# Transformer block with RMS norm, biased attention, gated convolution and feed-forward

A Trainium2 kernel in raw Bass, and a series of changes to it. Each change is traced through the code, then its result is given.

The kernel multiplies by the weights on the tensor engine in three passes over high and low weight parts, which the Pool engine splits from staged units with `straight`. Prompt attention runs 32 steps: `scores(t)` fills PSUM banks from 0 on, the vector engine biases each row block into `prow(t, h)`, the scalar engine exponentiates it, and the block is then scaled by `normalise` and transposed by `turn`. The fills listed in `FILLS` rotate through banks 4, 5 and 6 and are copied into `p_turn`, from which `values` accumulates into bank 7. Sample attention uses banks 0 to 2 and is threaded between the value jobs and the 36 convolution jobs, which use banks 3 to 7. Each engine has its own queue, and counting semaphores such as `job_done`, `s_kept`, `biased`, `normed` and `act_copied` order the queues against each other.

## The inputs

The reference program's inputs, by name, type and shape:

~~~text
x_prompt: float32 [1, 1024, 1024]
x_sample: float32 [8, 4, 1024]
state_attn_k: float32 [1, 8, 2048, 8, 64]
state_attn_v: float32 [1, 8, 2048, 8, 64]
state_conv: float32 [1, 8, 2, 512]
norm_mix_g: float32 [1, 1024]
w_in: float32 [1, 1024, 3072]
w_conv: float32 [1, 3, 512]
w_out: float32 [1, 1024, 1024]
norm_ffn_g: float32 [1, 1024]
w_gate: float32 [1, 1024, 2816]
w_up: float32 [1, 1024, 2816]
w_down: float32 [1, 2816, 1024]
norm_final_g: float32 [1024]
~~~

## The kernel

This version passes the check below. Parts that the changes do not touch are left out, as marked.

~~~python
from contextlib import ExitStack
import numpy as np
import concourse.bass as bass
from concourse import mybir
F32 = mybir.dt.float32
F32R = mybir.dt.float32r
I32 = mybir.dt.int32
I16 = mybir.dt.int16
ALU = mybir.AluOpType
ACT = mybir.ActivationFunctionType
AX = mybir.AxisListType
P = 128
D = 1024
KT = D // P
PROMPT = 1024
NB, NT = 8, 4
SAMP = NB * NT
TOK = PROMPT + SAMP
NC = 3
CH = TOK // NC
HEADS, HD = 8, 64
DA = HEADS * HD
PAST = 2048
FF = 2816
GROUPS = FF // (2 * P)
EPS = 1e-6
LN2, LN3 = float(np.log(2.0)), float(np.log(3.0))
MASKED = -1e30
SLOPE = [2.0 ** -(h + 1) for h in range(HEADS)]
FAR = 1536
KEYS = 4 * FAR // 16 + PAST - FAR
KBLK = KEYS // P
ROW = KEYS + SAMP
HALF = ROW // 2
QK_UNITS, V_UNITS, CONV_UNITS, OUT_UNITS, FFN_UNITS = 8, 4, 12, 8, 6 * GROUPS
UNITS = QK_UNITS + V_UNITS + CONV_UNITS + OUT_UNITS + FFN_UNITS
# ... lines 37 to 39 left out
RING = 3
STAGE = 2
QK_JOBS = QK_UNITS * NC
VT = PROMPT // P + 1
V_JOBS = 2 * VT
CONV_JOBS = CONV_UNITS * NC
IN_JOBS = QK_JOBS + V_JOBS + CONV_JOBS
def f32(ap):
    return ap.bitcast(F32)
def build(nc, xT, w, gains, taps, conv_state, state_k, state_v, yT, kT, v_out, conv_tail):
    with ExitStack() as ctx:
        def sb(name, shape, dt=F32):
            return ctx.enter_context(nc.sbuf_tensor(name, shape, dt))
        def sem(name):
            return ctx.enter_context(nc.semaphore(name))
        with nc.sbuf_tensor("late", [P, 2, KT, TOK], F32) as late:
# ... lines 56 to 63 left out
        with nc.sbuf_tensor("v_buf", [P, 2, 2048], F32) as v_buf:
# ... lines 65 to 67 left out
        out32 = sb("out32", [P, 4, CH])
        s_turn = sb("s_turn", [P, 8, P])
        work = sb("work", [P, 4244])
        age_i = sb("age_i", [P, 1024], I16)
# ... lines 72 to 77 left out
        gate_cell = sb("gate_cell", [P, 2])
        row_neg, row_sum, row_rec = (sb(n, [P, 8]) for n in ("row_neg", "row_sum", "row_rec"))
        k_s = sb("k_s", [P, 4, SAMP])
        v_s = sb("v_s", [SAMP, DA])
        q_blk = sb("q_blk", [P, 4, NB, NT * HEADS])
        row_i, row_f = sb("row_i", [P, 4], I32), sb("row_f", [P, 4])
        slope_i = sb("slope_i", [P, 1], I32)
# ... lines 85 to 111 left out
        s_row = out32[:, :, :].rearrange("p a t -> p (a t)")[:, 0:ROW]
        o_b = resid[:, 0:512]
        stack = [resid[:, 5376:8448], late[:, 1, 4:8, :].rearrange("p k t -> p (k t)")[:, 0:3072]]
        st_q = [s[:, 0:1024] for s in stack]
        st_k = [s[:, 1024:2048] for s in stack]
        st_v = [s[:, 2048:3072].rearrange("p (k e) -> p k e", k=KT) for s in stack]
        late_p = late[:, 0, 4:8, :].rearrange("p k t -> p (k t)")
        p_turn = [[v_buf[:, b, :].rearrange("p (k t) -> p k t", k=KT) for b in range(2)],
                  [late_p[:, 2048 * b:2048 * b + 2048].rearrange("p (k t) -> p k t", k=KT) for b in range(2)]]
        def prow(t, h):
            i = t % KT
            n = P * (i + 1)
            if i == 0:
                return out32[:, :, :].rearrange("p a t -> p (a t)")[:, 1024 + P * h:1024 + P * h + P]
            if i == 1:
                return s_turn[:, 2 * h:2 * h + 2, :].rearrange("p a t -> p (a t)")
            base, room = ((3840, 768), (0, 896), (1792, 1024))[(i - 2) % 3]
            return resid[:, base + room * h:base + room * h + n]
        ps = ctx.enter_context(nc.psum_tensor("ps", [P, 8, 512], F32))
        q_d = nc.dram_tensor("q_d", [4, P, TOK], F32).ap()
# ... lines 132 to 134 left out
        rows_stored = [sem(f"rows_stored{i}") for i in range(OUT_RING)]
        k_ld, v_ld = [sem("k_ld0"), sem("k_ld1")], [sem("v_ld0"), sem("v_ld1")]
        qk_in, v_in = [sem("qk_in0"), sem("qk_in1")], [sem("v_in0"), sem("v_in1")]
        x2_in = [sem(f"x2_in{k}") for k in range(KT)]
        y_out = sem("y_out")
        made = sem("made")
        w_split = sem("w_split")
        pool_chain = sem("pool_chain")
        pool_lo = sem("pool_lo")
        last_ss = sem("last_ss")
        conv_lo, q_zeroed = sem("conv_lo"), sem("q_zeroed")
        ss_done, ss_all = sem("ss_done"), sem("ss_all")
        job_done = sem("job_done")
        s_scored, s_turned, s_pv, s_chan = sem("s_scored"), sem("s_turned"), sem("s_pv"), sem("s_chan")
        scored, turned, pv_done = sem("scored"), sem("turned"), sem("pv_done")
        sq_done, root, hi_done = sem("sq_done"), sem("root"), sem("hi_done")
        job_copied, h_copied, conv_hi = sem("job_copied"), sem("h_copied"), sem("conv_hi")
        s_exped, s_copied = sem("s_exped"), sem("s_copied")
        exped, act_copied, mix_hi, v_kept = sem("exped"), sem("act_copied"), sem("mix_hi"), sem("v_kept")
        h_sq, silu_done, hid_hi = sem("h_sq"), sem("silu_done"), sem("hid_hi")
        dve_chain = sem("dve_chain")
        mean_sq, y_done, lo_done = sem("mean_sq"), sem("y_done"), sem("lo_done")
        kept, own_put = sem("kept"), sem("own_put")
        c_used, b_used, tail_done = sem("c_used"), sem("b_used"), sem("tail_done")
        tables_done = sem("tables_done")
        s_biased, s_weighed, s_kept, s_mixed = sem("s_biased"), sem("s_weighed"), sem("s_kept"), sem("s_mixed")
        biased, rec_done, normed = sem("biased"), sem("rec_done"), sem("normed")
        dve_copied, mix_lo = sem("dve_copied"), sem("mix_lo")
        h_done, h_ss = sem("h_done"), sem("h_ss")
        hidden, hid_lo, added = sem("hidden"), sem("hid_lo"), sem("added")
        block = ctx.enter_context(nc.Block())
        def norm_slot(which, i):
            return sq6[i % 6] if which == 0 else out32[:, 2 + i % 2, :]
        def cols(c):
            return slice(CH * c, CH * (c + 1))
        def fill_tiles(f):
            t, h, k0, nk = FILLS[f]
            return (p_turn[h][t // 2 % 2][:, k0:k0 + nk, P * (t % 2):P * (t % 2) + P],
                    ps[:, 4 + f % 3, 0:P * nk].rearrange("p (k t) -> p k t", k=nk))
        @block.sync
        def _(sp):
            def unit(u, slot=None):
                if slot is not None or u >= STAGE:
                    sp.wait_ge(w_split, 2 * (u - STAGE) + 2)
                s = u % STAGE if slot is None else slot
                sp.dma_start(w_stage[:, s, :], w[u]).then_inc(w_in[s], 16)
# ... lines 181 to 188 left out
            def load_keys(m):
                b, hp = divmod(m, 4)
                if m >= 2:
                    sp.wait_ge(s_scored, m - 1)
                sp.dma_start(k_ring[m % 2][:, :, SAMP * (1 - b):SAMP * (1 - b) + KEYS],
                             state_k[hp, :, 4 * b:4 * b + 4, :]).then_inc(k_ld[m % 2], 16)
            def load_values(n):
                b, i = divmod(n, KBLK)
                if n >= 2:
                    sp.wait_ge(s_pv, n - 1)
                sp.dma_start(v_ring[n % 2], state_v[i, :, 4 * b:4 * b + 4, :]).then_inc(v_ld[n % 2], 16)
# ... lines 200 to 248 left out
            def load_queries_keys(g):
                sp.dma_start(st_q[g % 2], q_d[g, :, 0:PROMPT]).then_inc(qk_in[g % 2], 16)
                sp.dma_start(st_k[g % 2], kT[g, :, 0:PROMPT]).then_inc(qk_in[g % 2], 16)
            def load_pair_values(g):
                sp.dma_start(st_v[g % 2], v_out[0:PROMPT, P * g:P * g + P].rearrange("(k p) n -> p k n", p=P)
                             ).then_inc(v_in[g % 2], 16)
# ... lines 255 to 264 left out
            for g in (2, 3):
                unit(25 + g)
                sp.wait_ge(scored, KT * (g - 1))
                load_queries_keys(g)
                sp.wait_ge(pv_done, 4 * (g - 1))
                load_pair_values(g)
            sp.wait_ge(turned, fills_through(STEPS - 1))
            for k in range(KT):
                sp.dma_start(res[:, k, :], xT[:, k, :]).then_inc(x2_in[k], 16)
# ... lines 274 to 287 left out
        def _(pool):
            chain = Chain(pool, pool_chain)
            chain(pool.memset(ident[:, :], 0.0))
            pool.memset(ones[:, :], 1.0).then_inc(made, 1)
            chain(pool.affine_select(out=ident[:, :], in_=ident[:, :], compare_op=ALU.not_equal, fill=1.0,
                                     base=0, pattern=[[-1, P]], channel_multiplier=1))
            def split(u, slot, stage, arrived, released, hi=None, lo=None):
                pool.wait_ge(w_in[stage], arrived)
                if released is not None:
                    pool.wait_ge(job_done, released)
                    pool.tensor_tensor(gate_cell[:, 0:1], ones[:, 0:1], ones[:, 0:1], ALU.mult)
                hi, lo = (w_hi[:, slot, :], w_lo[:, slot, :]) if hi is None else (hi, lo)
                pool.tensor_copy(hi, w_stage[:, stage, :]).then_inc(w_split, 1)
                pool.wait_ge(w_split, 2 * u + 1)
                pool.tensor_tensor(lo, w_stage[:, stage, :], f32(hi), ALU.subtract).then_inc(w_split, 1)
            def straight(u):
                if u in (CONV0 - 1, UNITS - 1):
                    split(u, None, u % STAGE, 16 * (u // STAGE + 1), None, last_hi, last_lo)
                    return
                split(u, u % RING, u % STAGE, 16 * (u // STAGE + 1), jobs_through(u - RING) if u >= RING else None)
            straight(0)
            pool.iota(row_i[:, 0:1], pattern=[[0, 1]], base=0, channel_multiplier=1)
            pool.iota(col_i[:, :], pattern=[[1, 16]], base=0, channel_multiplier=0)
# ... lines 311 to 314 left out
            pool.iota(age_i[:, :], pattern=[[-1, 1024]], base=896, channel_multiplier=1).then_inc(made, 1)
            pool.memset(q_blk[:, :, :, :], 0.0).then_inc(q_zeroed, 1)
            straight(1)
            straight(2)
            for i in range(1, NC * KT, 2):
                c, k = divmod(i, KT)
                pool.wait_ge(hi_done, i + 1)
                pool.tensor_tensor(act_lo[:, k, cols(c)], norm_slot(0, i), f32(act_hi[:, k, cols(c)]),
                                   ALU.subtract).then_inc(pool_lo, 1)
            def conv_low(p):
                pool.wait_ge(conv_hi, p + 1)
                pool.tensor_tensor(pair_lo[:, p, :], acc_c, f32(pair_hi[:, p, :]), ALU.subtract).then_inc(conv_lo, 1)
            for u in range(3, OUT0 + 1):
                straight(u)
                if u >= CONV0 + 5 and (u - CONV0 - 5) % 3 == 0:
                    conv_low((u - CONV0 - 5) // 3)
            conv_low(3)
            pool.wait_ge(scored, KT)
            straight(OUT0 + 1)
            straight(OUT0 + 2)
            def hidden_low(it, u):
                g, half = lows_behind(u)
                if g is None:
                    return
                for i in range(NC * half, NC * half + NC):
                    f, c = divmod(i, NC)
                    pool.wait_ge(hid_hi, 12 * it + 6 * g + i + 1)
                    pool.tensor_tensor(pair_lo[:, 2 * (g % 2) + f, cols(c)], silu[:, f, cols(c)],
                                       f32(pair_hi[:, 2 * (g % 2) + f, cols(c)]), ALU.subtract).then_inc(hid_lo, 1)
            pool.wait_ge(pv_done, STEPS // 2)
            for u in range(OUT0 + 3, FFN0 + 16):
                straight(u)
                hidden_low(0, u)
            with pool.Fori(0, 4) as it:
                for s in range(12):
# ... lines 350 to 352 left out
                    hidden_low(it, u)
            straight(UNITS - 2)
            hidden_low(0, UNITS - 2)
            straight(UNITS - 1)
            for j, (n, c) in enumerate(LAST_ORDER):
                pool.wait_ge(h_sq, NC * KT + j + 1)
                if n == 0:
                    pool.tensor_copy(ssum[:, cols(c)], sq6[j % 6]).then_inc(last_ss, 1)
                else:
                    pool.wait_ge(last_ss, j)
                    pool.tensor_tensor(ssum[:, cols(c)], ssum[:, cols(c)], sq6[j % 6], ALU.add).then_inc(last_ss, 1)
        @block.tensor
        def _(pe):
            def unit_ready(u):
                pe.wait_ge(w_split, 2 * u + 2)
            def three_pass(out, unit_slot, k, wcols, rhs_hi, rhs_lo, first, last):
                hi, lo = w_hi[:, unit_slot, wcols], w_lo[:, unit_slot, wcols]
                pe.matmul(out, hi, rhs_hi, start=first, stop=False)
                pe.matmul(out, hi, rhs_lo, start=False, stop=False)
                return pe.matmul(out, lo, rhs_hi, start=False, stop=last)
            def tile_job(bank, c, slot):
                for k in range(KT):
                    mm = three_pass(ps[:, bank, 0:CH], slot, k, slice(P * k, P * k + P),
                                    act_hi[:, k, cols(c)], act_lo[:, k, cols(c)], k == 0, k == KT - 1)
                mm.then_inc(job_done, 1)
# ... lines 378 to 404 left out
            def sample_turn(b):
                first, own = SAMP * (1 - b), KEYS * b
                pe.wait_ge(s_exped, b + 1)
                for i in range(KBLK):
                    mm = pe.transpose(ps[:, i // 4, P * (i % 4):P * (i % 4) + P],
                                      s_row[:, first + P * i:first + P * i + P], ident[:, :])
                pe.transpose(ps[0:SAMP, 1, 384:512], s_row[:, own:own + SAMP], ident[:, :]).then_inc(s_turned, 1)
            def sample_own_values(b):
                pe.wait_ge(s_copied, 3 * b + 3)
                pe.wait_ge(v_kept, 2)
                if b:
                    pe.wait_ge(s_kept, 1)
                for j in range(4):
                    pe.matmul(ps[32 * j:32 * j + 32, 2, :], s_turn[0:SAMP, 7, 32 * j:32 * j + 32], v_s[:, :],
                              start=True, stop=False)
            def sample_values(n):
                b, i = divmod(n, KBLK)
                pe.wait_ge(v_ld[n % 2], 16 * (n // 2 + 1))
                for j in range(4):
                    mm = pe.matmul(ps[32 * j:32 * j + 32, 2, :], s_turn[:, i, 32 * j:32 * j + 32], v_ring[n % 2][:, j, :],
                                   start=False, stop=(i == KBLK - 1))
                mm.then_inc(s_pv, 1)
            def sample_channels(b):
                pe.wait_ge(s_weighed, b + 1)
                for n in range(4):
                    mm = pe.matmul(ps[:, 2, 16 * n:16 * n + 16], o_b[:, P * n:P * n + P], sel_t[:, :],
                                   start=True, stop=True)
                mm.then_inc(s_chan, 1)
            for i in range(V_JOBS):
# ... lines 434 to 448 left out
                if i in SCORES_BEHIND:
                    sample_scores(SCORES_BEHIND.index(i))
            def scores(t):
                g, i = divmod(t, KT)
                n = P * (i + 1)
                if i == 0:
                    pe.wait_ge(qk_in[g % 2], 32 * (g // 2 + 1))
                if t == 0:
                    pe.wait_ge(s_copied, 6)
                    pe.wait_ge(s_kept, 2)
                if t == 4:
                    pe.wait_ge(b_used, 12)
                if t:
                    pe.wait_ge(biased, 2 * t)
                for half in range(1 if n <= 512 else 2):
                    width = min(n - 512 * half, 512)
                    for h in range(2):
                        r = slice(HD * h, HD * h + HD)
                        mm = pe.matmul(ps[:, 2 * h + half, 0:width], st_q[g % 2][r, P * i:P * i + P],
                                       st_k[g % 2][r, 512 * half:512 * half + width], start=True, stop=True)
                mm.then_inc(scored, 1)
            def turn(t):
                for f in range(fills_through(t - 1), fills_through(t)):
                    h, k0, nk = FILLS[f][1:]
                    if f >= 3:
                        copied, n = copies(f - 3)
                        pe.wait_ge((act_copied, dve_copied)[copied], n)
                    pe.wait_ge(normed, 2 * t + h + 1)
                    for k in range(nk):
                        mm = pe.transpose(ps[:, 4 + f % 3, P * k:P * k + P],
                                          prow(t, h)[:, P * (k0 + k):P * (k0 + k) + P], ident[:, :])
                    mm.then_inc(turned, 1)
            def values(u, part):
                g, i = u // 4, 2 * (u % 4) + 1
                half = (i + 1) // 2
                if part == 0:
                    pe.wait_ge(v_in[g % 2], 16 * (g // 2 + 1))
                    pe.wait_ge(act_copied, copied_through(2 * u + 1, 0))
                    if copied_through(2 * u + 1, 1):
                        pe.wait_ge(dve_copied, copied_through(2 * u + 1, 1))
                    if u:
                        pe.wait_ge(mix_lo, u)
                for k in range(half * part, half * part + half):
                    qs = slice(P, 256) if k == i else slice(0, 256)
                    for h in range(2):
                        r = slice(HD * h, HD * h + HD)
                        mm = pe.matmul(ps[r, 7, qs], st_v[g % 2][:, k, r], p_turn[h][u % 2][:, k, qs],
                                       start=(k == 0), stop=(k == i))
                if part:
                    mm.then_inc(pv_done, 1)
            def out_job(j):
                n, c = OUT_ORDER[j]
                unit_ready(OUT0 + n)
                if j < 2:
                    pe.wait_ge(biased, 2 * STEPS)
                if j >= 6:
                    pe.wait_ge(h_done, j - 5)
                if j == 2:
                    pe.wait_ge(act_copied, copied_through(STEPS - 1, 0))
                    pe.wait_ge(dve_copied, copied_through(STEPS - 1, 1))
                for i, k in enumerate((4, 5, 6, 7, 0, 1, 2, 3)):
                    hi, lo = (act_hi, act_lo) if k < 4 else (pair_hi, pair_lo)
                    if k == 3 and n == 0:
                        pe.wait_ge(mix_lo, STEPS // 2 - 2 + c)
                    mm = three_pass(ps[:, j % 6, 0:CH], (OUT0 + n) % RING, k, slice(P * k, P * k + P),
                                    hi[:, k % 4, cols(c)], lo[:, k % 4, cols(c)], i == 0, i == KT - 1)
                mm.then_inc(job_done, 1)
            def conv_bank_free(cj):
                if cj < 0:
                    pe.wait_ge(job_copied, QK_JOBS + 12 + conv_bank(cj) - IN_BANK + 1)
                    return
                p, r = divmod(cj, 9)
                pe.wait_ge((h_copied, c_used, b_used)[r // NC], NC * p + r % NC + 1)
            for cj in range(CONV_JOBS):
# ... lines 523 to 538 left out
                    sample_channels(0)
                if cj == 17:
                    sample_turn(1)
                if cj == 19:
                    sample_own_values(1)
                if cj in LATE_VALUES_BEHIND:
                    sample_values(KBLK + LATE_VALUES_BEHIND.index(cj))
                if cj == 31:
                    sample_channels(1)
                if cj == 33:
                    scores(0)
                if cj == 34:
                    scores(1)
            pe.wait_ge(h_copied, 12)
            pe.wait_ge(c_used, 12)
            pe.wait_ge(b_used, 12)
            for t in range(2, STEPS):
                scores(t)
                turn(t - 2)
                if t >= 4:
                    values((t - 4) // 2, t % 2)
            pe.wait_ge(conv_lo, 4)
            pe.wait_ge(s_mixed, 2)
            turn(STEPS - 2)
            values(STEPS // 2 - 2, 0)
            out_job(0)
            turn(STEPS - 1)
            values(STEPS // 2 - 2, 1)
            out_job(1)
            values(STEPS // 2 - 1, 0)
            values(STEPS // 2 - 1, 1)
            def sum_of_squares(which, c):
                pe.wait_ge((h_ss, last_ss)[which], chunk_end(which, c))
                if which == 0 and c == 2:
                    pe.wait_ge(mean_sq, NC + 1)
                bank = 6 + c % 2 if which == 0 else c
                pe.matmul(ps[:, bank, 0:CH], ones[:, :], ssum[:, cols(c)], start=True, stop=True).then_inc(ss_all, 1)
            for j in range(2, NC * KT):
# ... lines 577 to 598 left out
            def down(it, g, last=False):
# ... lines 600 to 606 left out
                for i in range(NC * KT):
# ... lines 608 to 613 left out
                    for f in range(2):
                        hi, lo = (last_hi, last_lo) if last and f else (w_hi[:, (u0 + f) % RING], w_lo[:, (u0 + f) % RING])
                        hi, lo = hi[:, P * n:P * n + P], lo[:, P * n:P * n + P]
                        out = ps[:, 6 + i % 2, 0:CH]
# ... lines 618 to 621 left out
                    mm.then_inc(job_done, 1)
                    if last and i in LAST_SUMS_BEHIND:
                        sum_of_squares(1, LAST_SUMS_BEHIND.index(i))
                if last:
# ... lines 626 to 633 left out
        def _(act):
            def copy(out, in_):
                return act.activation(out, in_, ACT.Copy)
            def take_root(which, c):
                act.wait_ge(mean_sq, NC * which + c + 1)
                act.activation(rstd[:, cols(c)], rstd[:, cols(c)], ACT.Sqrt).then_inc(root, 1)
            def normal_hi(which, c):
                for k in range(KT):
                    i = KT * c + k
                    act.wait_ge(y_done, NC * KT * which + i + 1)
                    copy(act_hi[:, k, cols(c)], norm_slot(which, i)).then_inc(hi_done, 1)
# ... lines 645 to 668 left out
            def sample_exp(b):
                act.wait_ge(s_biased, b + 1)
                act.activation(s_row, s_row, ACT.Exp, scale=-1.0, bias=s_neg[:, b:b + 1],
                               accum_out=s_sum[:, b:b + 1]).then_inc(s_exped, 1)
            def sample_turned(b):
                act.wait_ge(s_turned, b + 1)
                if b:
                    act.wait_ge(s_pv, KBLK)
                copy(s_turn[:, 0:4, :], ps[:, 0, :].rearrange("p (i r) -> p i r", i=4)).then_inc(s_copied, 1)
                copy(s_turn[:, 4:7, :], ps[:, 1, 0:384].rearrange("p (i r) -> p i r", i=3)).then_inc(s_copied, 1)
                copy(s_turn[0:SAMP, 7, :], ps[0:SAMP, 1, 384:512]).then_inc(s_copied, 1)
            def conv_gates(p):
                if p:
# ... lines 682 to 688 left out
            def conv_high(p):
                act.wait_ge(b_used, NC * p + NC)
                copy(pair_hi[:, p, :], acc_c).then_inc(conv_hi, 1)
# ... lines 692 to 702 left out
            def exponential(t, h):
                x = 2 * (t % 4) + h
                act.wait_ge(biased, 2 * t + h + 1)
                act.activation(prow(t, h), prow(t, h), ACT.Exp, scale=-1.0, bias=row_neg[:, x:x + 1],
                               accum_out=row_sum[:, x:x + 1]).then_inc(exped, 1)
            def turned_copies(t, h):
                for f in range(fills_through(t - 1), fills_through(t)):
                    if copies(f)[0] == 0 and FILLS[f][1] == h:
                        act.wait_ge(turned, f + 1)
                        if t >= 4:
                            act.wait_ge(pv_done, t // 2 - 1)
                        copy(*fill_tiles(f)).then_inc(act_copied, 1)
            def mixed_high(u):
                g, q = u // 4, 256 * (u % 4)
                act.wait_ge(pv_done, u + 1)
                copy(act_hi[:, g, q:q + 256], ps[:, 7, 0:256]).then_inc(mix_hi, 1)
            for t in range(STEPS + 2):
                if t % 2 == 0 and t >= 6:
                    mixed_high((t - 6) // 2)
                for h in range(2):
                    if t >= 2:
                        turned_copies(t - 2, h)
                    if t < STEPS:
                        exponential(t, h)
                if t == 1:
                    conv_high(3)
            mixed_high(STEPS // 2 - 2)
            mixed_high(STEPS // 2 - 1)
            def square(which, j):
                n, c = H_ORDERS[which][j]
                act.wait_ge(h_done, NC * KT * which + j + 1)
                if j >= 6:
                    act.wait_ge((h_ss, last_ss)[which], j - 5)
                act.activation(sq6[j % 6], res[:, n, cols(c)], ACT.Square).then_inc(h_sq, 1)
            for j in range(NC * KT):
# ... lines 738 to 767 left out
        def _(dve):
# ... lines 769 to 805 left out
            def table_steps():
                yield from key_steps()
                yield from count_steps(count8, age_i[:, :], age_i[:, :], work[:, 2048:2560].bitcast(I16),
                                       work[:, 0:1024], work[:, 1024:2048], 8.0)
            def mean_square(which, c):
                if which == 0:
                    dve.wait_ge(ss_done, KT)
                else:
                    dve.wait_ge(ss_all, NC * (which - 1) + c + 1)
                bank = 6 + c % 2 if which == 1 else c
                dve.tensor_scalar(rstd[:, cols(c)], ps[:, bank, 0:CH], 1.0 / D, EPS, ALU.mult, ALU.add).then_inc(mean_sq, 1)
            def normal(which, c, k, dst):
                if k == 0:
                    dve.wait_ge(root, NC * which + c + 1)
                    chain(dve.reciprocal(rstd[:, cols(c)], rstd[:, cols(c)]))
                dve.scalar_tensor_tensor(dst, res[:, k, cols(c)], g_sb[:, which, k:k + 1], rstd[:, cols(c)],
                                         ALU.mult, ALU.mult).then_inc(y_done, 1)
            def norm(which, c):
                def low(i):
                    k = i % KT
                    if which == 0 and k % 2:
                        return
                    dve.wait_ge(hi_done, NC * KT * which + i + 1)
                    dve.tensor_tensor(act_lo[:, k, cols(c)], norm_slot(which, i), f32(act_hi[:, k, cols(c)]),
                                      ALU.subtract).then_inc(lo_done, 1)
# ... lines 831 to 849 left out
            def put_own(m):
                b, hp = divmod(m, 4)
                if m >= 2:
                    dve.wait_ge(s_scored, m - 1)
                dve.tensor_copy(k_ring[m % 2][:, :, KEYS * b:KEYS * b + SAMP],
                                k_s[:, hp, :].unsqueeze(1).broadcast_to([P, 4, SAMP])).then_inc(own_put, 1)
# ... lines 856 to 879 left out
            def sample_biased(b):
# ... lines 881 to 886 left out
                dve.tensor_tensor_reduce(
                    s_row.rearrange("p (a n) -> p a n", a=2), ps[:, 0:2, 0:HALF],
                    key_bias[:, SAMP * b:SAMP * b + ROW].rearrange("p (a n) -> p a n", a=2), -HD ** -0.5, 3e38,
                    ALU.add, ALU.min, s_neg[:, b:b + 1]).then_inc(s_biased, 1)
            def sample_weighed(b):
                dve.wait_ge(s_pv, KBLK * (b + 1))
                dve.wait_ge(s_scored, 8)
                chain(dve.reciprocal(s_rec[:, b:b + 1], s_sum[:, b:b + 1]))
                dve.scalar_tensor_tensor(o_b, ps[:, 2, :], s_rec[:, b:b + 1],
                                         head_mask[:, :, :].rearrange("p h d -> p (h d)"), ALU.mult,
                                         ALU.mult).then_inc(s_weighed, 1)
            def sample_kept(b):
                dve.wait_ge(s_chan, b + 1)
                dve.tensor_copy(o_s[:, :, 16 * b:16 * b + 16],
                                ps[:, 2, 0:64].rearrange("p (n t) -> p n t", n=4)).then_inc(s_kept, 1)
            def conv_gated(p):
                for c in range(NC):
                    cj = 9 * p + NC + c
                    dve.wait_ge(job_done, QK_JOBS + V_JOBS + cj + 1)
                    dve.wait_ge(h_copied, NC * p + c + 1)
                    gate = ps[:, conv_bank(cj), 0:CH]
                    if c < NC - 1:
                        dve.tensor_tensor(u_c[:, 2 + CH * c:2 + CH * c + CH], gate, h_c[:, cols(c)],
                                          ALU.mult).then_inc(c_used, 1)
                    else:
                        n = CH - SAMP
                        chain(dve.tensor_tensor(u_c[:, 2 + CH * c:2 + PROMPT], gate[:, 0:n], h_c[:, CH * c:PROMPT], ALU.mult))
                        dve.tensor_tensor(u_s[:, :, 2:6], gate[:, n:CH].rearrange("p (b t) -> p b t", b=NB),
                                          h_c[:, PROMPT:].rearrange("p (b t) -> p b t", b=NB),
                                          ALU.mult).then_inc(c_used, 1)
                chain(dve.tensor_copy(u_s[:, :, 0:2], cst_sb[:, p, :, :]))
                dve.wait_ge(c_used, NC * p + NC)
            def conv_taps(p):
                if p:
                    dve.wait_ge(conv_lo, p)
                acc_s = acc_c[:, PROMPT:].rearrange("p (b t) -> p b t", b=NB)
                for k in range(3):
                    w_k = taps_sb[:, p, k:k + 1]
                    for acc, u in ((acc_c[:, 0:PROMPT], u_c[:, k:k + PROMPT]), (acc_s, u_s[:, :, k:k + NT])):
                        if k == 0:
                            chain(dve.tensor_scalar(acc, u, w_k, None, ALU.mult))
                        else:
                            chain(dve.scalar_tensor_tensor(acc, u, w_k, acc, ALU.mult, ALU.add))
                chain(dve.tensor_copy(tail_sb[:, p, 0:2], u_c[:, PROMPT:PROMPT + 2]))
                dve.tensor_copy(tail_sb[:, p, 2:18].rearrange("p (b t) -> p b t", b=NB), u_s[:, :, 4:6]
                                ).then_inc(tail_done, 1)
            def conv_out(p, c):
                cj = 9 * p + 2 * NC + c
                dve.wait_ge(job_done, QK_JOBS + V_JOBS + cj + 1)
                dve.tensor_tensor(acc_c[:, cols(c)], ps[:, conv_bank(cj), 0:CH], acc_c[:, cols(c)],
                                  ALU.mult).then_inc(b_used, 1)
            def head_bias(g, h):
                chain(dve.scalar_tensor_tensor(bias_h[h][g % 2], age_i[:, :], -8.0 * SLOPE[2 * g + h], count8,
                                               ALU.mult, ALU.add))
            def biased_scores(t, h):
                i, x = t % KT, 2 * (t % 4) + h
                n = P * (i + 1)
                dve.tensor_tensor_reduce(
                    prow(t, h), ps[:, 2 * h:2 * h + 2, :].rearrange("p a b -> p (a b)")[:, 0:n],
                    bias_h[h][t // KT % 2][:, 896 - P * i:1024], -HD ** -0.5, 3e38, ALU.add, ALU.min,
                    row_neg[:, x:x + 1]).then_inc(biased, 1)
            def reciprocals(t):
                x = 2 * (t % 4)
                dve.wait_ge(exped, 2 * t + 2)
                dve.reciprocal(row_rec[:, x:x + 2], row_sum[:, x:x + 2]).then_inc(rec_done, 1)
            def normalise(t):
                dve.wait_ge(rec_done, t + 1)
                for h in range(2):
                    x = 2 * (t % 4) + h
                    dve.tensor_scalar(prow(t, h), prow(t, h), row_rec[:, x:x + 1], None, ALU.mult).then_inc(normed, 1)
            def turned_copies(t):
                for f in range(fills_through(t - 1), fills_through(t)):
                    if copies(f)[0] == 1:
                        dve.wait_ge(turned, f + 1)
                        if t >= 4:
                            dve.wait_ge(pv_done, t // 2 - 1)
                        dve.tensor_copy(*fill_tiles(f)).then_inc(dve_copied, 1)
            def mixed_low(u):
                g, q = u // 4, 256 * (u % 4)
                dve.wait_ge(mix_hi, u + 1)
                dve.tensor_tensor(act_lo[:, g, q:q + 256], ps[:, 7, 0:256], f32(act_hi[:, g, q:q + 256]),
                                  ALU.subtract).then_inc(mix_lo, 1)
            def step(t):
                if t < STEPS:
                    dve.wait_ge(scored, t + 1)
                    if last_use(t) is not None:
                        dve.wait_ge(turned, fills_through(last_use(t)))
                    biased_scores(t, 0)
                if 1 <= t <= STEPS:
                    reciprocals(t - 1)
                if t < STEPS:
                    biased_scores(t, 1)
                if 1 <= t <= STEPS:
                    normalise(t - 1)
                if t % 2 == 0 and t >= 6:
                    mixed_low((t - 6) // 2)
                if t >= 2:
                    turned_copies(t - 2)
                if t < STEPS - KT and t % KT in (3, 4):
                    if t == 3:
                        dve.wait_ge(conv_lo, 4)
                    head_bias(t // KT + 1, t % KT - 3)
            sample_biased(0)
# ... lines 990 to 999 left out
            sample_biased(1)
            sample_kept(0)
            conv_out(1, 0)
            conv_out(1, 1)
            conv_out(1, 2)
            conv_gated(2)
            conv_taps(2)
            conv_out(2, 0)
            conv_out(2, 1)
            conv_out(2, 2)
            sample_weighed(1)
            conv_gated(3)
            sample_kept(1)
            conv_taps(3)
            head_bias(0, 0)
            head_bias(0, 1)
            conv_out(3, 0)
            step(0)
            conv_out(3, 1)
            step(1)
            conv_out(3, 2)
            dve.wait_ge(job_done, IN_JOBS)
            dve.wait_ge(s_kept, 2)
            dve.tensor_copy(act_hi[:, 0:4, PROMPT:TOK], o_s[:, :, :]).then_inc(s_mixed, 1)
            dve.wait_ge(s_mixed, 1)
            dve.tensor_tensor(act_lo[:, 0:4, PROMPT:TOK], o_s[:, :, :], f32(act_hi[:, 0:4, PROMPT:TOK]),
                              ALU.subtract).then_inc(s_mixed, 1)
            for t in range(2, STEPS + 2):
                step(t)
            mixed_low(STEPS // 2 - 2)
            mixed_low(STEPS // 2 - 1)
            def add_product(which, j):
                n, c = H_ORDERS[which][j]
# ... lines 1033 to 1056 left out
            def hidden_of(it, g, first=False):
                job = OUT_JOB0 + 24 + 6 if first else 72 * it + FFN_JOB0 + 36 * g + 6
                for i in range(6):
# ... lines 1060 to 1062 left out
                    dve.tensor_tensor(silu[:, f, cols(c)], ps[:, 3 * f + c, 0:CH], silu[:, f, cols(c)],
                                      ALU.mult).then_inc(hidden, 1)
            hidden_of(0, 0, first=True)
            with dve.Fori(0, 5) as it:
# ... lines 1067 to 1088 left out
    def __init__(self, eng, sem):
        self.eng, self.sem, self.base, self.n = eng, sem, 0, 0
    def __call__(self, ins):
        ins.then_inc(self.sem, 1)
        self.n += 1
        self.eng.wait_ge(self.sem, self.base + self.n)
    def loop(self, it, per, turns):
        self.base, self.per, self.turns = it * per, per, turns
        return self.n
    def end(self, start):
        assert self.n - start == self.per, (self.n - start, self.per)
        self.base, self.n = 0, start + self.per * self.turns
QK_ORDER = [(n, c) for c in range(NC) for n in (0, 1)] + [(n, c) for n in range(2, QK_UNITS) for c in range(NC)]
OUT_ORDER = [(n, c) for c in range(NC) for n in (0, 1)] + [(n, c) for n in range(2, OUT_UNITS - 3) for c in range(NC)] + [
    (n, c) for c in range(NC) for n in range(OUT_UNITS - 3, OUT_UNITS)]
LAST_ORDER = [(n, c) for c in range(NC) for n in range(KT)]
FIRST_GATES = [(f, c) for c in range(NC) for f in range(2)]
H_ORDERS = [OUT_ORDER, LAST_ORDER]
CONV_RING = 5
OUT_RING = 4
IN_BANK = 2
STEPS = 4 * KT
FIRST_KEYS_BEHIND = [1, 2]
SCORES_BEHIND = [1, 2, 9, 14]
LATE_SCORES_BEHIND = [4, 4, 9, 12]
VALUES_BEHIND = [3, 5, 7, 9, 10, 11, 13]
LATE_VALUES_BEHIND = [19, 20, 21, 22, 23, 25, 26]
# ... lines 1116 to 1118 left out
LOWS = NC * KT // 2
SUMS_BEHIND = [18, 22]
LAST_SUMS_BEHIND = [11, 19]
def chunk_end(which, c):
    return max(j for j, (n, cc) in enumerate(H_ORDERS[which]) if cc == c) + 1
def jobs_through(u):
    if u < QK_UNITS:
        return QK_ORDER.index((u, NC - 1)) + 1
    if u < CONV0:
        return QK_JOBS + VT * ((u - QK_UNITS) // 2 + 1)
    if u < OUT0:
        return QK_JOBS + V_JOBS + NC * (u - CONV0 + 1)
    if u < FFN0:
        return IN_JOBS + OUT_ORDER.index((u - OUT0, NC - 1)) + 1
    if u < FFN0 + 2:
        return IN_JOBS + len(OUT_ORDER) + FIRST_GATES.index((u - FFN0, NC - 1)) + 1
    if u < FFN0 + 4:
        return IN_JOBS + NC * (u - OUT0 + 1)
    g, s = divmod(u - FFN0 - 4, 6)
    base = OUT_JOB0 + 24 + 12 + 36 * g
    return base + (NC * (s + 1) if s < 4 else 36)
def lows_behind(u):
    if u in (FFN0 + 5, FFN0 + 6):
        return 0, u - FFN0 - 5
    g, s = divmod(u - FFN0 - 3, 6)
    return (g, s) if g >= 1 and s < 2 else (None, None)
def conv_bank(cj):
    return 3 + cj % CONV_RING
def kept_through(j):
    return sum((2 if n < 4 else 1) for n, c in QK_ORDER[:j + 1] if c == NC - 1)
ROWS_STORED = [len(range(s, QK_JOBS + V_JOBS, OUT_RING)) for s in range(OUT_RING)]
def fills():
    out = []
    for t in range(STEPS):
        i = t % KT
        for h in range(2):
            out += [(t, h, k, min(i + 1 - k, 4)) for k in range(0, i + 1, 4)]
    return out
FILLS = fills()
def fills_through(t):
    return sum(1 for f in FILLS if f[0] <= t)
def by_vector(fill):
    t, h, k0, nk = fill
    return int(k0 > 0 and h == 1)
def copies(f):
    return by_vector(FILLS[f]), sum(1 for g in FILLS[:f + 1] if by_vector(g) == by_vector(FILLS[f]))
def copied_through(t, by):
    return sum(1 for f in FILLS if f[0] <= t and by_vector(f) == by)
def last_use(t):
    i = t % KT
    back = t - KT if i < 2 else t - 3 if i >= 5 else t - {2: 5, 3: 5, 4: 5}[i]
    return back if back >= 0 else None
def weight_units(w_in, w_out, w_gate, w_up, w_down):
    def tile(w, c):
        return w[:, c:c + P].reshape(KT, P, P).transpose(1, 0, 2).reshape(P, 1024)
    def wide(w, c, half):
        return w[512 * half:512 * half + 512, c:c + 256].reshape(4, P, 256).transpose(1, 0, 2).reshape(P, 1024)
    def gates(g):
        return [tile(w_gate, 256 * g), tile(w_gate, 256 * g + P), tile(w_up, 256 * g), tile(w_up, 256 * g + P)]
    def downs(g):
        return [w_down[256 * g + P * f:256 * g + P * f + P, :] for f in range(2)]
# ... lines 1180 to 1189 left out
def in_reach(state):
    rows = np.asarray(state)[0].reshape(NB, PAST, DA)
    far = rows[:, :FAR].reshape(NB, FAR // 16, 16, DA)[:, :, :NT].reshape(NB, FAR // 16 * NT, DA)
    return np.concatenate([far, rows[:, FAR:]], axis=1)
def kernel(x_prompt, x_sample, state_attn_k, state_attn_v, state_conv, norm_mix_g, w_in, w_conv, w_out,
# ... lines 1195 to 1212 left out
    args = [nc.dram_tensor(f"in_{n}", v.shape, F32, kind="ExternalInput").ap() for n, v in arrays.items()]
    args += [nc.dram_tensor(f"out_{n}", s, F32, kind="ExternalOutput").ap() for n, s in outs.items()]
# ... lines 1215 to 1226 left out
~~~

## The check

Each version is built for the chip and then run in the instruction-level simulator with its race detector on. The run must end, and the outputs must be finite and agree with the reference within bounds. A version can fail by a data race (a PSUM bank conflict among them), a semaphore race, a deadlock, NaN or inf, wrong values, a read of memory that it has not written, or a refusal by the build. The simulator fills memory that was never written with NaN and refuses most reads of bytes that still belong to an earlier tile.

## Change 1, to the kernel above

~~~diff
--- before.py
+++ after.py
@@ -141,7 +141,7 @@
         w_split = sem("w_split")
         pool_chain = sem("pool_chain")
         pool_lo = sem("pool_lo")
-        last_ss = sem("last_ss")
+        normed, last_ss = sem("normed"), sem("last_ss")
         conv_lo, q_zeroed = sem("conv_lo"), sem("q_zeroed")
         ss_done, ss_all = sem("ss_done"), sem("ss_all")
         job_done = sem("job_done")
@@ -158,7 +158,7 @@
         c_used, b_used, tail_done = sem("c_used"), sem("b_used"), sem("tail_done")
         tables_done = sem("tables_done")
         s_biased, s_weighed, s_kept, s_mixed = sem("s_biased"), sem("s_weighed"), sem("s_kept"), sem("s_mixed")
-        biased, rec_done, normed = sem("biased"), sem("rec_done"), sem("normed")
+        biased, rec_done = sem("biased"), sem("rec_done")
         dve_copied, mix_lo = sem("dve_copied"), sem("mix_lo")
         h_done, h_ss = sem("h_done"), sem("h_ss")
         hidden, hid_lo, added = sem("hidden"), sem("hid_lo"), sem("added")
@@ -328,10 +328,20 @@
                 straight(u)
                 if u >= CONV0 + 5 and (u - CONV0 - 5) % 3 == 0:
                     conv_low((u - CONV0 - 5) // 3)
+            def normalise(t):
+                pool.wait_ge(rec_done, t + 1)
+                for h in range(2):
+                    x = 2 * (t % 4) + h
+                    pool.tensor_scalar(prow(t, h), prow(t, h), row_rec[:, x:x + 1], None, ALU.mult).then_inc(normed, 1)
+            normalise(0)
+            normalise(1)
             conv_low(3)
-            pool.wait_ge(scored, KT)
-            straight(OUT0 + 1)
-            straight(OUT0 + 2)
+            for t in range(2, STEPS):
+                normalise(t)
+                if t == KT:
+                    straight(OUT0 + 1)
+                if t == 2 * KT:
+                    straight(OUT0 + 2)
             def hidden_low(it, u):
                 g, half = lows_behind(u)
                 if g is None:
@@ -545,9 +555,9 @@
                     sample_values(KBLK + LATE_VALUES_BEHIND.index(cj))
                 if cj == 31:
                     sample_channels(1)
+                if cj == 32:
+                    scores(0)
                 if cj == 33:
-                    scores(0)
-                if cj == 34:
                     scores(1)
             pe.wait_ge(h_copied, 12)
             pe.wait_ge(c_used, 12)
@@ -949,11 +959,6 @@
                 x = 2 * (t % 4)
                 dve.wait_ge(exped, 2 * t + 2)
                 dve.reciprocal(row_rec[:, x:x + 2], row_sum[:, x:x + 2]).then_inc(rec_done, 1)
-            def normalise(t):
-                dve.wait_ge(rec_done, t + 1)
-                for h in range(2):
-                    x = 2 * (t % 4) + h
-                    dve.tensor_scalar(prow(t, h), prow(t, h), row_rec[:, x:x + 1], None, ALU.mult).then_inc(normed, 1)
             def turned_copies(t):
                 for f in range(fills_through(t - 1), fills_through(t)):
                     if copies(f)[0] == 1:
@@ -976,8 +981,6 @@
                     reciprocals(t - 1)
                 if t < STEPS:
                     biased_scores(t, 1)
-                if 1 <= t <= STEPS:
-                    normalise(t - 1)
                 if t % 2 == 0 and t >= 6:
                     mixed_low((t - 6) // 2)
                 if t >= 2:
@@ -1009,10 +1012,10 @@
             conv_out(2, 2)
             sample_weighed(1)
             conv_gated(3)
-            sample_kept(1)
             conv_taps(3)
             head_bias(0, 0)
             head_bias(0, 1)
+            sample_kept(1)
             conv_out(3, 0)
             step(0)
             conv_out(3, 1)
~~~

The change moves `normalise` from the vector engine to the Pool queue, interleaves it with `conv_low(3)` and the weight splits, issues `scores(0)` and `scores(1)` one convolution job earlier, and delays `sample_kept(1)`. Two things are to be checked: whether every wait in the new Pool order is met by work not queued behind it, and whether `s_kept` reaches 2 without needing jobs issued after `scores(0)`.

`normalise(0)` and `normalise(1)` wait for `rec_done` 1 and 2, given by `reciprocals` in `step(1)` and `step(2)`. These need `scored` 2 and 3, `exped` 2 and 4 and, through `scores(2)`, `b_used` 12; the first wait for `conv_lo` 4 stands in `step(3)`. `straight(OUT0 + 1)` follows `normalise(8)`, which needs scores through step 9; `unit(27)`, held by its `w_split` 52, guards loads for steps 16 on. `straight(OUT0 + 2)` follows `normalise(16)`, whose query load stands before `unit(28)`. No Pool wait rests on later Pool work. `reciprocals(t + 4)` rewrites step t's `row_rec` cells after `turned` waits covering step t, and `turn(t)` waited for `normed`.

`sample_kept(1)` stands behind `conv_gated(3)`, needing `job_done` 24 + 18 + 33 = 75, and `conv_taps(3)`, needing `conv_lo` 3, which rests on `b_used` 9 from job 26. `s_chan` 2 comes from behind job 31. All are issued before `scores(0)`, so `s_kept` reaches 2. `scores(1)` needs `biased` 2, which follows `conv_out(3, 0)` on job 33, issued in front of it.

Verdict: it passes the check.

Result: the version passed the check.

## Change 2, on top of change 1

~~~diff
--- before.py
+++ after.py
@@ -555,9 +555,9 @@
                     sample_values(KBLK + LATE_VALUES_BEHIND.index(cj))
                 if cj == 31:
                     sample_channels(1)
-                if cj == 32:
+                if cj == 33:
                     scores(0)
-                if cj == 33:
+                if cj == 34:
                     scores(1)
             pe.wait_ge(h_copied, 12)
             pe.wait_ge(c_used, 12)
@@ -1154,19 +1154,18 @@
     out = []
     for t in range(STEPS):
         i = t % KT
-        for h in range(2):
-            out += [(t, h, k, min(i + 1 - k, 4)) for k in range(0, i + 1, 4)]
+        out += [(t, h, 0, min(i + 1, 4)) for h in range(2)]
+        if i >= 4:
+            out += [(t, h, 4, i - 3) for h in range(2)]
     return out
 FILLS = fills()
 def fills_through(t):
     return sum(1 for f in FILLS if f[0] <= t)
-def by_vector(fill):
-    t, h, k0, nk = fill
-    return int(k0 > 0 and h == 1)
 def copies(f):
-    return by_vector(FILLS[f]), sum(1 for g in FILLS[:f + 1] if by_vector(g) == by_vector(FILLS[f]))
+    by = 1 if FILLS[f][2] else 0
+    return by, sum(1 for g in FILLS[:f + 1] if (1 if g[2] else 0) == by)
 def copied_through(t, by):
-    return sum(1 for f in FILLS if f[0] <= t and by_vector(f) == by)
+    return sum(1 for f in FILLS if f[0] <= t and (1 if f[2] else 0) == by)
 def last_use(t):
     i = t % KT
     back = t - KT if i < 2 else t - 3 if i >= 5 else t - {2: 5, 3: 5, 4: 5}[i]
~~~

The change orders each step's `FILLS` by key block before head, gives all second-block copies to the vector engine, and moves `scores(0)` and `scores(1)` one convolution job later. Two things are to be checked: whether `act_copied` and `dve_copied` count copies in the order `copies(f)` assumes for bank reuse, and whether the waits in `scores`, `step` and `conv_out` can all be met in the new order.

Each step now lists (t, 0, 0) and (t, 1, 0), then for i >= 4 (t, 0, 4) and (t, 1, 4). `copies` gives the first two to the scalar engine and the others to the vector engine. The scalar loop takes h = 0 before h = 1, and the vector loop walks f upwards; the Trainium skill's PSUM page calls both queues strict FIFO. Count n therefore names that engine's n-th fill. In step 5, f = 12 reuses bank 4 from f = 9 at `act_copied` 10: eight copies of steps 0 to 3, then f = 8 and f = 9. f = 13 reuses bank 5 from f = 10 at `dve_copied` 1, given in `step(6)`, whose `scored` 7 precedes `turn(5)`.

`sample_kept(1)` needs convolution jobs only through 32, so `scores(0)` behind job 33 finds `s_kept` 2. `conv_out(3, 0)` uses job 33, `step(0)` uses `scored` 1 and gives `biased` 2, and `scores(1)` behind job 34 proceeds. `conv_out(3, 1)` uses job 34, `step(1)` uses `scored` 2, and `conv_out(3, 2)` uses job 35. Every wait points to earlier work.

Verdict: it passes the check.

Result: the version passed the check.

## Change 3, on top of change 2

~~~diff
--- before.py
+++ after.py
@@ -555,9 +555,9 @@
                     sample_values(KBLK + LATE_VALUES_BEHIND.index(cj))
                 if cj == 31:
                     sample_channels(1)
+                if cj == 32:
+                    scores(0)
                 if cj == 33:
-                    scores(0)
-                if cj == 34:
                     scores(1)
             pe.wait_ge(h_copied, 12)
             pe.wait_ge(c_used, 12)
~~~

The change issues `scores(0)` and `scores(1)` one convolution job earlier, behind jobs 32 and 33. Two things are to be checked: whether `s_kept` reaches 2 using only convolution jobs issued before `scores(0)`, given where `sample_kept(1)` stands, and whether `biased` reaches 2 for `scores(1)` through `conv_out(3, 0)` and `step(0)` without needing a job that the tensor queue issues later.

The vector queue runs `sample_weighed(1)`, `conv_gated(3)`, `conv_taps(3)`, two `head_bias` calls and then `sample_kept(1)`. `conv_gated(3)` waits for `job_done` up to 24 + 18 + 33 = 75, which is job 32. `conv_taps(3)` waits for `conv_lo` 3 from `conv_low(2)`, which stands on the Pool queue before `normalise(0)` and needs `conv_hi` 3, resting on `b_used` 9 and job 26. `s_chan` 2 comes from `sample_channels(1)` behind job 31, released by `sample_weighed(1)`. All this work is issued before `scores(0)` behind job 32, so `s_kept` reaches 2, and the last sample read of bank 2 has ended by then. `s_copied` 6 covers bank 0 in the same way.

`scores(1)` waits for `biased` 2. `conv_out(3, 0)` needs `job_done` 76, which is job 33, and that job is issued between the two calls. `step(0)` then needs `scored` 1; `last_use(0)` is `None`, so it has no `turned` wait, and its two `biased_scores` calls raise `biased` to 2. Jobs 34 and 35 follow and feed `conv_out(3, 1)` and `conv_out(3, 2)`, so no wait rests on a job queued behind it.

Verdict: it passes the check.

Result: the version passed the check.

## Change 4, to the kernel above

~~~diff
--- before.py
+++ after.py
@@ -1151,8 +1151,9 @@
     out = []
     for t in range(STEPS):
         i = t % KT
-        for h in range(2):
-            out += [(t, h, k, min(i + 1 - k, 4)) for k in range(0, i + 1, 4)]
+        out += [(t, h, 0, min(i + 1, 4)) for h in range(2)]
+        if i >= 4:
+            out += [(t, h, 4, i - 3) for h in range(2)]
     return out
 FILLS = fills()
 def fills_through(t):
~~~

The change orders each step's `FILLS` by key block before head and leaves `by_vector` and the copy loops as they are. Two things are to be checked: whether the scalar engine's `turned_copies` increments `act_copied` in the order in which `copies(f)` numbers its fills, and whether the `turned` waits of the copies and the bank-reuse waits of `turn` can all be met in the new order.

`by_vector` leaves the scalar engine every k0 = 0 fill and also (t, 0, 4). Step 4 now holds f = 8 (4, 0, 0), f = 9 (4, 1, 0), f = 10 (4, 0, 4) and f = 11 (4, 1, 4). Steps 0 to 3 hold eight scalar copies, so `copies` numbers f = 9 as 10 and f = 10 as 11. The scalar loop goes by head: `turned_copies(4, 0)` copies f = 8 and f = 10, `exponential(6, 0)` follows, and only then does `turned_copies(4, 1)` copy f = 9. `act_copied` 10 is thus given by f = 10.

f = 12, the first fill of step 5, uses bank 4 + 12 % 3 = 4, the bank of f = 9. `turn(5)` waits for `act_copied` 10 and `normed` 11, and neither covers the copy of f = 9. The tensor engine can transpose into bank 4 while the scalar engine still reads it.

The waits themselves can be met: f = 10 needs count 8, f = 11 needs 9, and f = 13 needs 11, which the copy of f = 9 gives. No circle forms; the unordered accesses to bank 4 break the version.

Verdict: it fails with a data race.

Result: the version failed with a data race.

~~~text
PsumBankConflict: PSUM bank conflict (core 0): PE WRITE(ps) and the earlier Activation READ(ps) both use PSUM bank 4, partitions 0-31, and nothing orders them: the earlier instruction is Activation instruction #128 and engine PE is only synchronized with Activation instructions through #126. Two engines may not access one 2048-byte PSUM bank within the same 32-partition quadrant at the same time, reads included and whether or not their bytes overlap (here partitions 0-127 on Activation and 0-127 on PE): the bank is one single-ported RAM per partition and the hardware does not arbitrate. On trn2 the NEFF runs to completion and NRT reports TRAINIUM_NC_ERROR_TYPE_PSUM_COLLISION (NRT_EXEC_COMPLETED_WITH_ERR, code 1004), a colliding read can return corrupted data and a colliding Activation or DVE write is mostly dropped; measured for every pairing of a PE write, an Activation read or write and a DVE read or write in one block, clean across quadrants and across banks. Order the two with a semaphore wait, or put them on different banks. (neuron-cc's scheduler fences such pairs, in a pass concourse does not run; Tile serializes the accesses to each PSUM bank.)
[cut]
~~~

## Change 5, on top of change 2

~~~diff
--- before.py
+++ after.py
@@ -555,9 +555,9 @@
                     sample_values(KBLK + LATE_VALUES_BEHIND.index(cj))
                 if cj == 31:
                     sample_channels(1)
+                if cj == 32:
+                    scores(0)
                 if cj == 33:
-                    scores(0)
-                if cj == 34:
                     scores(1)
             pe.wait_ge(h_copied, 12)
             pe.wait_ge(c_used, 12)
@@ -1012,6 +1012,7 @@
             conv_out(2, 2)
             sample_weighed(1)
             conv_gated(3)
+            sample_kept(1)
             conv_taps(3)
             head_bias(0, 0)
             head_bias(0, 1)
~~~

The change issues `scores(0)` and `scores(1)` one convolution job earlier and adds a `sample_kept(1)` call before `conv_taps(3)`, keeping the call after `head_bias(0, 1)`. Two things are to be checked: whether `biased` can reach 2 for `scores(1)` from jobs already issued, and whether every `sample_kept` read of `ps[:, 2, 0:64]` ends before `scores(0)`, released at `s_kept` 2, writes that bank.

`scores(1)`, now behind job 33, waits for `biased` 2. `conv_out(3, 0)` needs `job_done` 24 + 18 + 34 = 76, which is job 33, and `step(0)` needs `scored` 1 from `scores(0)` behind job 32. Both are issued ahead of `scores(1)`, so the two `biased_scores` calls of `step(0)` can give the count.

`sample_kept(0)` gives `s_kept` 1, the added call before `conv_taps(3)` gives 2, and the call kept after `head_bias(0, 1)` gives 3. The added call already releases `scores(0)`, whose h = 1 matmul writes `ps[:, 2, 0:128]`. At that moment the vector queue still has the taps, the two tail copies and both `head_bias` calls ahead of the last `sample_kept(1)`, which reads `ps[:, 2, 0:64]`. Its sole wait, `s_chan` 2, was met by `sample_channels(1)` behind job 31 and says nothing about `scores(0)`.

A tensor write and a vector read therefore share bank 2 on all partitions with nothing between them. The Trainium skill's PSUM page names this pairing a collision. A read after the matmul would also replace `o_s` columns 16 to 31 with scores.

Verdict: it fails with a data race.

Result: the version failed with a data race.

~~~text
PsumBankConflict: PSUM bank conflict (core 0): DVE READ(ps) and the earlier PE WRITE(ps) both use PSUM bank 2, partitions 0-31, and nothing orders them: the earlier instruction is PE instruction #1978 and engine DVE is only synchronized with PE instructions through #1976. Two engines may not access one 2048-byte PSUM bank within the same 32-partition quadrant at the same time, reads included and whether or not their bytes overlap (here partitions 0-127 on PE and 0-127 on DVE): the bank is one single-ported RAM per partition and the hardware does not arbitrate. On trn2 the NEFF runs to completion and NRT reports TRAINIUM_NC_ERROR_TYPE_PSUM_COLLISION (NRT_EXEC_COMPLETED_WITH_ERR, code 1004), a colliding read can return corrupted data and a colliding Activation or DVE write is mostly dropped; measured for every pairing of a PE write, an Activation read or write and a DVE read or write in one block, clean across quadrants and across banks. Order the two with a semaphore wait, or put them on different banks. (neuron-cc's scheduler fences such pairs, in a pass concourse does not run; Tile serializes the accesses to each PSUM bank.)
[cut]
~~~
